# A change to a kernel

A Trainium2 kernel in raw Bass. Each change is traced through the code before it is run; then its result is given, and at the end why.

## The inputs

From the reference program:

~~~python
D_MODEL = 2048
BATCH = 1
SEQ = 256
DEPTH = 2
DEC_BATCH = 8
DEC_SEQ = 8
PAST_LEN = 2048
PAGE_SIZE = 128
N_EVEN = (DEPTH + 1) // 2
N_ODD = DEPTH // 2
ATTN_HEADS = 16
KV_HEADS = 4
HEAD_DIM = 64
GQA_GROUP = ATTN_HEADS // KV_HEADS
ATTN_WIDTH = ATTN_HEADS * HEAD_DIM
KV_WIDTH = KV_HEADS * HEAD_DIM
WINDOW = 128
HGRN_DK = 128
HGRN_DV = 128
HGRN_HEADS = (D_MODEL // 2) // HGRN_DK
HGRN_WIDTH = HGRN_HEADS * HGRN_DK
HGRN_VWIDTH = HGRN_HEADS * HGRN_DV
HGRN_CHUNK = 64
CONV_WIDTH = D_MODEL
CONV_K = 3
EVEN_IN = 2 * ATTN_WIDTH + 2 * KV_WIDTH + 2 * HGRN_WIDTH + 2 * HGRN_VWIDTH
EVEN_MIX = ATTN_WIDTH + HGRN_VWIDTH
ODD_IN = 4 * CONV_WIDTH
RMS_EPS = 1e-6
MASK_VALUE = -1e30
MIN_FORGET = 1e-20
kernel_name = 'hybrid_swa_hgrn2_shortconv_step'
_drawn_inputs = setup_inputs
def setup_inputs(seed: int = 0) -> dict:
    key = jax.random.key(seed)
    k = jax.random.split(key, 21)
    f32 = jnp.float32
    def nrm(kk, shape, scale):
        return jax.random.normal(kk, shape, f32) * scale
    return {
        'x_prompt': nrm(k[0], (BATCH, SEQ, D_MODEL), 1.0),
        'x_sample': nrm(k[1], (DEC_BATCH, DEC_SEQ, D_MODEL), 1.0),
        'cache_k': nrm(k[2], (N_EVEN, DEC_BATCH, WINDOW, KV_HEADS, HEAD_DIM), 1.0),
        'cache_v': nrm(k[3], (N_EVEN, DEC_BATCH, WINDOW, KV_HEADS, HEAD_DIM), 1.0),
        'state_hgrn': nrm(k[4], (N_EVEN, DEC_BATCH, HGRN_HEADS, HGRN_DK, HGRN_DV), 0.5),
        'state_conv': nrm(k[5], (N_ODD, DEC_BATCH, CONV_K - 1, CONV_WIDTH), 1.0),
        'c_prompt': nrm(k[6], (BATCH, D_MODEL), 1.0),
        'c_sample': nrm(k[7], (DEC_BATCH, D_MODEL), 1.0),
        'norm_w': 1.0 + nrm(k[8], (DEPTH, D_MODEL), 0.02),
        'ada_w': nrm(k[9], (DEPTH, D_MODEL, 3 * D_MODEL), 0.5 * D_MODEL ** -0.5),
        'ada_b': nrm(k[10], (DEPTH, 3 * D_MODEL), 0.02),
        'even_w_in': nrm(k[11], (N_EVEN, D_MODEL, EVEN_IN), D_MODEL ** -0.5),
        'even_w_out': nrm(k[12], (N_EVEN, EVEN_MIX, D_MODEL), EVEN_MIX ** -0.5),
        'q_norm_w': 1.0 + nrm(k[13], (N_EVEN, HEAD_DIM), 0.02),
        'k_norm_w': 1.0 + nrm(k[14], (N_EVEN, HEAD_DIM), 0.02),
        'attn_sinks': nrm(k[15], (N_EVEN, ATTN_HEADS), 0.5),
        'hgrn_lb_logits': nrm(k[16], (N_EVEN, HGRN_WIDTH), 0.5),
        'hgrn_norm_w': 1.0 + nrm(k[17], (N_EVEN, HGRN_DV), 0.02),
        'odd_w_in': nrm(k[18], (N_ODD, D_MODEL, ODD_IN), D_MODEL ** -0.5),
        'odd_conv_w': nrm(k[19], (N_ODD, CONV_K, CONV_WIDTH), CONV_K ** -0.5),
        'odd_w_out': nrm(k[20], (N_ODD, CONV_WIDTH, D_MODEL), CONV_WIDTH ** -0.5),
    }
def setup_inputs(seed=0):
    import zlib
    import numpy as np
    out = dict(_drawn_inputs(seed))
    spreads = {}
    factors = {'q_norm_w': 42.924, 'k_norm_w': 8.572, 'attn_sinks': 64.0, 'hgrn_norm_w': 24.144}
    for name, (base, spread) in spreads.items():
        noise = np.random.default_rng([zlib.crc32(name.encode()), seed]).standard_normal(out[name].shape)
        drawn = base * np.exp(spread * noise) if base else spread * noise
        out[name] = __import__('jax').numpy.asarray(drawn.astype(out[name].dtype))
    for name, factor in factors.items():
        out[name] = (out[name] * factor).astype(out[name].dtype)
    return out
~~~

## The kernel

This version passes the check below. Parts that the changes do not touch are left out, as marked.

~~~python
from contextlib import ExitStack
import concourse.bass as bass
from concourse import mybir
F32 = mybir.dt.float32
F32R = mybir.dt.float32r
ALU = mybir.AluOpType
ACT = mybir.ActivationFunctionType
AX = mybir.AxisListType
ds = bass.ds
P = 128
D = 2048
KC = D // P
SEQ, NB, NJ = 256, 8, 8
NS = NB * NJ
T = SEQ + NS
NSEQ = 1 + NB
UC = 256
QK = 4
HEADS, KVH, HD, WIN = 16, 4, 64, 128
HH, DK = 8, 128
# ... lines 21 to 24 left out
U_KV, U_Q, U_QB, U_F, U_I, U_ZA, U_ZB, U_OUT0, U_IN1, U_OUT1 = 0, 2, 6, 10, 14, 18, 22, 26, 34, 66
U_END = 74
C_Q, C_K, C_V, C_QB, C_S, C_KB, C_I, C_Z = 0, 8, 10, 12, 20, 28, 36, 44
C_END = 60
C_X0 = C_Z
C_X1 = 0
# ... lines 31 to 36 stand in the diff
    def __call__(self, ins):
        ins.then_inc(self.sem, 1)
        self.n += 1
        return ins
    def settle(self):
        self.eng.wait_ge(self.sem, self.n if self.reg is None else self.reg * self.per + self.n)
    def enter(self, reg, per):
        self.reg, self.per, self.start = reg, per, self.n
    def leave(self, times):
        assert self.n - self.start == self.per, (self.n - self.start, self.per)
        self.n = self.start + self.per * times
        self.reg = None
def hybrid_step_kernel(nc, a, o):
    ctx = ExitStack()
    def sem(name):
        return ctx.enter_context(nc.semaphore(name))
# ... lines 53 to 62 left out
    raw = sb("raw", [P, 4, QK, UC])
    wh = sb("wh", [P, 4, QK, UC], F32R)
    o_wl = at[0]
    wl = sb("wl", [P, 4, QK, UC], F32R)
    adaw2 = sb("adaw2", [P, 4, QK, UC], F32, o_wl)
    o_adaw = at[0]
    adaw = sb("adaw", [P, 4, QK, UC])
    o_h = at[0]
    hh = sb("hh", [P, KC, T], F32R)
    hl = sb("hl", [P, KC, T], F32R)
    o_acts = at[0]
    acts = sb("acts", [P, C_END, T])
# ... lines 75 to 87 left out
    cond = sb("cond", [P, KC, 32])
    mods = sb("mods", [P, 96, NSEQ])
# ... lines 90 to 102 left out
    adab = vecs[:, 0:96]
# ... lines 104 to 107 left out
    qn, kn, hn = (vecs[:, V2 + 88 + n:V2 + 89 + n] for n in range(3))
# ... lines 109 to 148 left out
    bank = [ctx.enter_context(nc.psum_tensor(f"bank{n}", [P, 512], F32)) for n in range(4)]
    pproj = ctx.enter_context(nc.psum_tensor("pproj", [P, 4, 512], F32))
    s_wq = [sem(f"w_landed{n}") for n in range(4)]
    s_aq = [sem(f"ada_landed{n}") for n in range(4)]
    s_aq2 = [sem(f"ada2_landed{n}") for n in range(4)]
    h_nrm, h_aff = sem("h_normed"), sem("h_affine")
    s_cst, s_vec, s_xin, s_cin, s_scin = (sem(x) for x in ("const_landed", "vec_landed", "x_landed", "c_landed", "sc_landed"))
    hi_ready, lo_ready, quarter_used = (sem(x) for x in ("hi_ready", "lo_ready", "quarter_used"))
    h_sq, xc_new, lb_exp = sem("squared"), sem("x1_written"), sem("lb_exp")
    hp_out = sem("prompt_state_stored")
    bank_free = [sem("bank_free0"), sem("bank_free1")]
    h_hi, h_ready, hb_ready = sem("h_hi"), sem("h_ready"), sem("hb_ready")
    ada_used, ada_out, ada_sel, mod_done = (sem(x) for x in ("ada_used", "ada_out", "ada_sel", "mod_done"))
    pool_s, dve_s, act_s = sem("pool_steps"), sem("dve_steps"), sem("act_steps")
    consts = sem("consts")
    s_tp, s_tpe = sem("start_transposed"), sem("start_evacuated")
    vecs_done = sem("vecs_done")
    csig, cond_done = sem("csig"), sem("cond_done")
# ... lines 167 to 179 left out
    g_sc, g_st, g_u, g_s, g_o, g_osq, g_sum, g_ms, g_y, g_g, g_x = (
# ... lines 181 to 185 left out
    s0_in, hs_out, g_vz = [sem(f"s0_landed{n}") for n in range(3)], sem("state_stored"), sem("hg_vz")
# ... lines 187 to 192 left out
    w_in0, w_out0 = wview(a["even_w_in"][0]), wview(a["even_w_out"][0])
    w_in1, w_out1 = wview(a["odd_w_in"][0]), wview(a["odd_w_out"][0])
# ... lines 195 to 208 stand in the diff
            return
        with eng.Fori(0, n) as i:
            for s, per in steps:
                s.enter(i, per)
            body(i)
        for s, _ in steps:
            s.leave(n)
# ... lines 216 to 232 left out
    def _(sp):
# ... lines 234 to 236 left out
        sp.dma_start(vnat2[0:32, 0, :], a["norm_w"].rearrange("l (c p) -> (l c) p", p=P)).then_inc(s_vec, 16)
        sp.dma_start(vnat2[32:80, 0, :], a["odd_conv_w"].rearrange("l i (c p) -> (l i c) p", p=P)).then_inc(s_vec, 16)
        sp.dma_start(vnat2[80:88, 0, :], a["hgrn_lb_logits"].rearrange("l (c p) -> (l c) p", p=P)).then_inc(s_vec, 16)
        for n, name in ((0, "q_norm_w"), (1, "k_norm_w")):
            for half in range(2):
                sp.dma_start(vnat2[88 + n:89 + n, 0, 64 * half:64 * half + 64], a[name]).then_inc(s_vec, 16)
        sp.dma_start(vnat2[90:91, 0, :], a["hgrn_norm_w"]).then_inc(s_vec, 16)
        sp.dma_start(scnat[:, 0, :], a["state_conv"].rearrange("l b r d -> (l b r) d")).then_inc(s_scin, 16)
        def load_ada(G, col, layer):
# ... lines 246 to 282 stand in the diff
                load_unit(U_IN1 + 4 * i + k, w_in1, part * D + i * UC)
        loop(sp, 8, in1)
# ... lines 285 to 289 left out
    def _(pool):
# ... lines 291 to 341 left out
        pool.dma_start(lmask[64:128], lmask[0:64]).then_inc(s_cst, 16)
        pool.dma_start(sinkp[:, :], a["attn_sinks"][0:1, :].partition_broadcast(P)).then_inc(s_cst, 16)
# ... lines 344 to 350 stand in the diff
        pool.dma_start(vc[:], a["cache_v"][0].rearrange("b s k d -> s b (k d)")).then_inc(cache_in, 16)
        for n, (src, dst) in enumerate((("cache_k", "ck_s"), ("cache_v", "cv_s"))):
            pool.dma_start(o[dst][0, :, 0:WIN - NJ].rearrange("b s k d -> b (s k d)"),
                           a[src][0, :, NJ:WIN].rearrange("b s k d -> b (s k d)")).then_inc(passthru, 16)
        pool.wait_ge(t_sb, 3)
        for n, (src, dp, dst) in enumerate(((knat, "ck_p", "ck_s"), (vnat, "cv_p", "cv_s"))):
# ... lines 357 to 402 left out
        pool.wait_ge(hs_out, 16 * HH)
        pool.wait_ge(hp_out, 16 * HH)
# ... lines 405 to 407 left out
    def _(pe):
        mm, tr = nc.tensor.matmul, nc.tensor.transpose
        def unit(U, par, oph, opl, opset, between=None):
            b0 = 2 * par
# ... lines 412 to 420 stand in the diff
                    between()
                pe.wait_ge(lo_ready, 4 * base + q + 1)
                pe.wait_ge(h_ready, KC * opset + QK * q + QK)
                for m in range(2):
                    for k in range(QK):
                        kk = QK * q + k
                        out = pproj[:, b0 + m, 0:T]
                        cs = slice(m * P, m * P + P)
                        mm(out, wh[:, q, k, cs], oph[:, kk, :], start=(kk == 0), stop=False)
# ... lines 430 to 444 stand in the diff
                pe.wait_ge(mod_done, G)
            for m in range(2):
                last = mm(bank[1][:, NSEQ * m:NSEQ * m + NSEQ], adas[:, m * P:m * P + P], sel[:],
                          start=True, stop=True)
            last.then_inc(ada_sel, 1)
# ... lines 450 to 459 left out
            last = tr(bank[2][:, 16 * c:16 * c + 16], scnat[:, 0, c * P:c * P + P], ident[0:16, 0:16])
# ... lines 461 to 470 stand in the diff
                pe.wait_ge(xc_act, c - 1)
            for t in range(3):
                r = P if t < 2 else NS
# ... lines 474 to 483 stand in the diff
                pe.wait_ge(xc_act, KC)
            else:
                pe.wait_ge(ss_done, KC)
            mm(bank[2][:, 0:T], ones[:], ssq, start=True, stop=True).then_inc(ss_sum, 1)
        pe.wait_ge(consts, 2)
        pe.wait_ge(xc_act, KC)
        mm(bank[3][:, 0:WIN], rep8[:], m8[:, 0, 0:WIN], start=True, stop=True).then_inc(s_tp, 1)
# ... lines 491 to 501 stand in the diff
                pe.wait_ge(n_ms, s)
# ... lines 503 to 530 stand in the diff
            if j >= 3:
                pe.wait_ge(j_max, j - 2)
            ps = sc_ps[j % 3]
            if j < HEADS:
                kv, rows = j // 4, slice(64 * (j % 2), 64 * (j % 2) + 64)
# ... lines 536 to 564 left out
        def outputs(j):
# ... lines 566 to 569 left out
            if j < HEADS:
                kv = j // 4
# ... lines 572 to 596 left out
        for t, ps in enumerate((bank[0], bank[1], pproj[:, 3, :])):
# ... lines 598 to 603 left out
        for j in range(20):
# ... lines 605 to 609 left out
            if j >= 1:
# ... lines 611 to 618 stand in the diff
        def hgrn_scores(h):
# ... lines 620 to 631 left out
            kk, qq = acts[:, C_KB + h, :], acts[:, C_QB + h, :]
# ... lines 633 to 712 left out
        def spread_roots():
            pe.wait_ge(rsel, 1)
            pe.wait_ge(g_nt, 1)
            for h in range(HH):
                if h >= 2:
                    pe.wait_ge(g_y, h - 1)
                g = slice(32 * (h % 4), 32 * (h % 4) + 32)
                mm(bank[h % 2][:, 0:T], blk[g, :], orow[g, T * (h // 4):T * (h // 4) + T], start=True, stop=True)\
# ... lines 721 to 734 stand in the diff
            ada_select(40 + i)
# ... lines 736 to 750 left out
        def out1(i):
            first = isinstance(i, int) and i == 0
# ... lines 753 to 762 left out
    def _(act):
        A = nc.scalar.activation
        st = Steps(act, act_s)
        def split_hi(U, q):
            act.wait_ge(s_wq[q], 16 * U + 16)
            if not isinstance(U, int) or U > 0:
                act.wait_ge(quarter_used, 4 * U + q - 3)
            A(wh[:, q], raw[:, q], ACT.Copy).then_inc(hi_ready, 1)
        def around(U, evac, last=False):
            if not last:
                for q in range(3):
                    split_hi(U + 1, q)
            if evac:
                act.wait_ge(quarter_used, 4 * U + 4)
                act.wait_ge(hi_ready, 4 * U + 7)
# ... lines 778 to 783 stand in the diff
                act.wait_ge(ada_sel, G)
            A(adas[:], bank[0][:, 0:UC], ACT.Copy).then_inc(ada_out, 1)
        act.wait_ge(s_tp, 1)
        A(soft[:, 0:KC * NSEQ], bank[0][:, 0:KC * NSEQ], ACT.Sigmoid).then_inc(csig, 1)
        act.wait_ge(s_tp, 2)
# ... lines 789 to 796 stand in the diff
            if c >= 2:
                act.wait_ge(sqr, c)
# ... lines 799 to 806 stand in the diff
        A(smask[:, WIN:WIN + 512], bank[3][:, 0:512], ACT.Copy).then_inc(s_tpe, 1)
# ... lines 808 to 814 left out
        def modulate(layer, j, par):
            n = KC // 2 * layer + j + 1
            h = hbs[par]
            act.wait_ge(h_nrm, n)
            for e in range(2):
                sh = mods[:, ds(48 * layer + 2 * j + e, 1), 0:1].rearrange("p c s -> p (c s)")
                s1c = s1[:, ds(2 * j + e, 1), 0:1].rearrange("p c s -> p (c s)")
                last = A(h[:, e, 0:SEQ], h[:, e, 0:SEQ], ACT.Identity, bias=sh, scale=s1c)
            last.then_inc(h_aff, 1)
            act.wait_ge(hb_ready, n)
            act.wait_ge(h_aff, n)
            A(hh[:, ds(2 * j, 2), :], h, ACT.Copy).then_inc(h_hi, 1)
        def head_squares(x, s):
            if not (isinstance(s, int) and s == 0):
                act.wait_ge(n_q, s)
            A(soft[:, 0:2 * T].rearrange("p (m t) -> p m t", m=2), x, ACT.Square).then_inc(n_sq, 1)
        def head_rsqrt(s):
            act.wait_ge(n_ms, s + 1)
            act_y = soft[:, 2 * T:4 * T]
            rsqrt(act_y, soft[:, 0:2 * T]).then_inc(n_y, 1)
        nc.scalar.preload_act_table_set("natural_log_exp_and_others")
# ... lines 836 to 868 stand in the diff
                            act.wait_ge(g_f, n + 1)
                            A(acts[:, ds(C_S + 2 * n, 2), :], acts[:, ds(C_S + 2 * n, 2), :], ACT.Ln, scale=16.0)\
                                .then_inc(g_ln, 1)
                        elif name == "f":
                            A(acts[:, ds(C_S + 4 * i + 2 * p, 2), :], ps, ACT.Sigmoid)
# ... lines 874 to 889 stand in the diff
            hbuf, half = hbufs[h % 2], 4 * SEQ
# ... lines 891 to 908 left out
        for t, ps in enumerate((bank[0], bank[1], pproj[:, 3, :])):
# ... lines 910 to 953 left out
        for h in range(HH):
# ... lines 955 to 974 left out
            A(om[g, h // 4, :], pproj[g, 3, 0:T], ACT.Copy).then_inc(g_ms, 1)
# ... lines 976 to 978 left out
        for c in range(HH, KC):
            act.wait_ge(g_y, c - HH + 1)
            A(hh[:, c, :], acts[:, C_Z + c, :], ACT.Copy).then_inc(h_hi, 1)
# ... lines 982 to 992 stand in the diff
        def in1(i):
            ada_evac(40 + i)
            for k in range(4):
                U = U_IN1 + 4 * i + k
# ... lines 997 to 1003 stand in the diff
                        A(sz, ps, ACT.Sigmoid).then_inc(e_z, 1)
                around(U, evac)
                if k == 3:
                    for m in range(2):
                        act.wait_ge(e_y, 2 * i + m + 1)
                        A(yh[:, ds(2 * i + m, 1), :], gc[:, m:m + 1, :], ACT.Copy).then_inc(e_yh, 1)
# ... lines 1010 to 1020 left out
        def out1(i):
            first, last = (isinstance(i, int) and i == n for n in (0, 3))
# ... lines 1023 to 1036 left out
    def _(dve):
        V = nc.vector
        st = Steps(dve, dve_s)
        tt, tsc, stt = V.tensor_tensor, V.tensor_scalar, V.scalar_tensor_tensor
        def split_lo(U, q):
            dve.wait_ge(hi_ready, 4 * U + q + 1)
            tt(wl[:, q], raw[:, q], wh[:, q].bitcast(F32), ALU.subtract).then_inc(lo_ready, 1)
        def around(U, evac, last=False):
# ... lines 1045 to 1047 left out
            if evac:
                dve.wait_ge(quarter_used, 4 * U + 4)
                if not last:
                    dve.wait_ge(lo_ready, 4 * U + 7)
# ... lines 1052 to 1057 stand in the diff
               adab[:, ds(2 * G, 2)][:, :, None].to_broadcast([P, 2, NSEQ]), ALU.add).then_inc(mod_done, 1)
        def seqs(ap):
            return ap.rearrange("p (b j) -> p b j", j=NJ)
        dve.wait_ge(csig, 1)
        dve.wait_ge(consts, 1)
        tt(cond[:, :, 0:NSEQ], bank[0][:, 0:KC * NSEQ].rearrange("p (c s) -> p c s", c=KC),
# ... lines 1064 to 1079 stand in the diff
            st(stt(t, t, -0.5, m, ALU.mult, ALU.mult))
            st.settle()
            return stt(y, t, 1.5, y, ALU.add, ALU.mult)
        def token_norm(layer):
            dve.wait_ge(ss_sum, layer + 1)
            tsc(hb[:, 0, :], bank[2][:, 0:T], 1.0 / D, EPS, ALU.mult, ALU.add).then_inc(ms_ready, 1)
# ... lines 1086 to 1088 left out
        def scales(layer, j, n):
            return st(stt(s1[:, ds(j, n), :], mods[:, ds(48 * layer + 16 + j, n), :], 1.0,
                          nw[:, ds(16 * layer + j, n)][:, :, None].to_broadcast([P, n, NSEQ]), ALU.add, ALU.mult))
        def modulate(layer, j, par, cx):
            n = KC // 2 * layer + j + 1
            h = hbs[par]
            tt(h, acts[:, ds(cx + 2 * j, 2), :], rstd[:, None, :].to_broadcast([P, 2, T]), ALU.mult).then_inc(h_nrm, 1)
            dve.wait_ge(h_nrm, n)
            hs = h[:, :, SEQ:T].rearrange("p c (b j) -> p c b j", j=NJ)
            s1c = s1[:, ds(2 * j, 2), 1:NSEQ][:, :, :, None].to_broadcast([P, 2, NB, NJ])
            sh = mods[:, ds(48 * layer + 2 * j, 2), 1:NSEQ][:, :, :, None].to_broadcast([P, 2, NB, NJ])
            st(tt(hs, hs, s1c, ALU.mult))
            st.settle()
            tt(hs, hs, sh, ALU.add).then_inc(hb_ready, 1)
        def low_part(layer, j, par):
            dve.wait_ge(h_hi, KC // 2 * layer + KC * layer + j + 1)
            tt(hl[:, ds(2 * j, 2), :], hbs[par], hh[:, ds(2 * j, 2), :].bitcast(F32), ALU.subtract).then_inc(h_ready, 2)
# ... lines 1106 to 1109 left out
        st(tt(lb[:, 1, :], lb[:, 1, :], lb[:, 2, :], ALU.mult))
        st.settle()
        st(tt(lb[:, 2, :], lb[:, 1, :], lb[:, 1, :], ALU.subtract))
# ... lines 1113 to 1133 stand in the diff
                last = tsc(soft[:, m * T:m * T + T], bank[2 + m][:, 0:T], 1.0 / HD, EPS, ALU.mult, ALU.add)
            last.then_inc(n_ms, 1)
            dve.wait_ge(n_y, s + 1)
            y = soft[:, 2 * T:4 * T]
            st(newton(y, soft[:, 0:2 * T], norm[:, 2 * T:4 * T]))
            st.settle()
            stt(x, x, w, y.rearrange("p (m t) -> p m t", m=2), ALU.mult, ALU.mult).then_inc(n_q, 1)
        def forget(n):
# ... lines 1142 to 1151 left out
            st.settle()
            for m in range(2):
                last = V.tensor_tensor_scan(s2[:, m, :], rmask[:], lnf[:, m, :], 0.0, ALU.mult, ALU.add)
# ... lines 1155 to 1160 stand in the diff
                    U = U0 + 2 * i + p
                    evac = None
                    if name in ("za", "zb"):
                        def evac():
                            dve.wait_ge(z_sig, U - U_ZA + 1)
                            dve.wait_ge(stored, 16)
                            tt(acts[:, ds(C_Z + 2 * (U0 - U_ZA) + 4 * i + 2 * p, 2), :], pproj[:, 2 * p:2 * p + 2, 0:T],
                               hb, ALU.mult).then_inc(bank_free[p], 1)
                    if name == "i":
                        def evac():
# ... lines 1171 to 1183 stand in the diff
            b, kd = acts[:, C_S + h, :], hbuf[:, O_KD:O_B]
            for n, (base, width, lv) in enumerate(SPANS):
# ... lines 1186 to 1200 left out
        def weighted(h):
# ... lines 1202 to 1204 left out
            kk, qq = acts[:, C_KB + h, :], acts[:, C_QB + h, :]
# ... lines 1206 to 1368 left out
        def out0(i):
            for p in range(2):
                def evac():
                    residual(i, p, 32, xc_new, acts[:, ds(C_X1 + 4 * i + 2 * p, 2), :])
                    dve.wait_ge(h_sq, KC + 2 * i + p + 1)
                    for m in range(2):
# ... lines 1375 to 1381 stand in the diff
            if j >= 2:
                dve.wait_ge(h_ready, 2 * KC + 2 * j - 2)
            modulate(1, j, j % 2, C_X1)
# ... lines 1385 to 1388 left out
        def in1(i):
            for k in range(4):
                U = U_IN1 + 4 * i + k
                ps = pproj[:, 2 * (k % 2):2 * (k % 2) + 2, 0:T]
                def evac():
                    if k == 0:
                        for m in range(2):
# ... lines 1396 to 1408 stand in the diff
                            V.tensor_copy(cl[:, 0:2], cin[:, m, 256:258])
                            V.tensor_copy(cl[:, 2:18].rearrange("p (b r) -> p b r", r=2), cs[:, :, 8:10]).then_inc(e_cs, 1)
# ... lines 1411 to 1419 left out
                    elif k == 2:
                        for m in range(2):
                            tt(gc[:, m, 0:SEQ], ps[:, m, 0:SEQ], cv[:, m, 0:SEQ], ALU.mult)
# ... lines 1423 to 1433 stand in the diff
                if k == 3:
                    for m in range(2):
                        dve.wait_ge(e_yh, 2 * i + m + 1)
                        tt(yl[:, ds(2 * i + m, 1), :], gc[:, m:m + 1, :], yh[:, ds(2 * i + m, 1), :].bitcast(F32),
                           ALU.subtract).then_inc(h_ready, 1)
# ... lines 1439 to 1468 left out
~~~

## The check

Each version is built for the chip and then run in the instruction-level simulator with its race detector on. The run must end, and the outputs must be finite and agree with the reference within bounds. A version can fail by a data race, a semaphore race, a deadlock, NaN or inf, wrong values, a read of memory that it has not written, or a refusal by the build. The simulator fills memory that was never written with NaN and refuses most reads of bytes that still belong to an earlier tile. The race detector takes semaphore waits and drains, with what follows from them, as order. Queue order serves between TensorE's matmuls and transposes, except in the row-tile case below; on another engine it does not order a compute instruction's write after an earlier compute instruction's read, whatever the distance. It also counts as data races, when nothing orders them, two engines on one PSUM bank and 32-partition quadrant, reads included; two matmuls from different row tiles of one tiling mode into one bank and quadrant; and two Pool instructions in which different Q7 cores both read or both write the same 16 partitions, the cores being counted from each operand's start partition. A wait on an engine's compute instruction covers its earlier compute instructions. Most reads of SBUF or PSUM bytes last written under another tensor's name are refused, padding included.

## Change 1, to the kernel above

~~~diff
--- before.py
+++ after.py
@@ -31,6 +31,11 @@
 C_Y = 20
 C_IN = 0
 GA = 16
+NA = 8
+NE = 4 * NA
+BOFF = 2 * NA - NA // 2
+ADA_COL = [g // 2 + 8 * (g % 2) for g in range(GA)]
+ADA_AT = [0, 3, 6, 8, 10, 12, 14, 16, 16]
 class Steps:
     def __init__(self, eng, sem):
         self.eng, self.sem, self.n, self.reg, self.per = eng, sem, 0, None, 0
@@ -195,14 +200,16 @@
     w_ada = [wview(a["ada_w"][n]) for n in range(2)]
     B = UC
     phases = [
-        ("kv", U_KV, 1, w_in0, lambda i: 4 * B, 0, None),
-        ("q", U_Q, 2, w_in0, lambda i: 2 * i * B, 0, 16),
-        ("qb", U_QB, 2, w_in0, lambda i: 10 * B + 2 * i * B, 0, 20),
-        ("f", U_F, 2, w_in0, lambda i: 14 * B + 2 * i * B, 0, 24),
-        ("i", U_I, 2, w_in0, lambda i: 18 * B + 2 * i * B, 0, 28),
-        ("za", U_ZA, 2, w_in0, lambda i: 6 * B + 2 * i * B, 0, 32),
-        ("zb", U_ZB, 2, w_in0, lambda i: 22 * B + 2 * i * B, 0, 36),
+        ("qb", U_QB + 2, 1, w_in0, lambda i: 12 * B, 0, 16),
+        ("f", U_F, 2, w_in0, lambda i: 14 * B + 2 * i * B, 0, 18),
+        ("i", U_I, 2, w_in0, lambda i: 18 * B + 2 * i * B, 0, 22),
+        ("za", U_ZA, 2, w_in0, lambda i: 6 * B + 2 * i * B, 0, 26),
+        ("zb", U_ZB, 2, w_in0, lambda i: 22 * B + 2 * i * B, 0, 30),
     ]
+    early = [(C_K, 4 * B, 1.0), (C_V, 5 * B, 1.0)] + [(C_Q + 2 * n, n * B, 1.0) for n in range(4)] + [
+        (C_QB + 2 * n, (10 + n) * B, float(DK) ** -0.5) for n in range(2)]
+    def ada_done(j):
+        return [g for g in range(4) if ADA_AT[j] < 4 * g + 4 <= ADA_AT[j + 1]]
     def loop(eng, n, body, *steps):
         if n == 1:
             body(0)
@@ -246,37 +253,56 @@
             for s in range(4):
                 sp.wait_ge(ada_used, 4 * G - 3 + s)
                 sp.dma_start(adaw[:, s], w_ada[layer][:, QK * s:QK * s + QK, ds(col, UC)]).then_inc(s_aq[s], 16)
-        def load_ada_pair(i):
-            for e, (buf, landed) in enumerate(((adaw, s_aq), (adaw2, s_aq2))):
-                for s in range(4):
-                    if not (isinstance(i, int) and i == 0):
-                        sp.wait_ge(ada_used, 8 * i + 4 * e - 7 + s)
-                    sp.dma_start(buf[:, s], w_ada[0][:, QK * s:QK * s + QK, ds((2 * i + e) * UC, UC)])\
-                        .then_inc(landed[s], 16)
+        def load_ada_chunk(cc):
+            G, s = divmod(cc, 4)
+            if G in (2, 3, 4):
+                sp.wait_ge(ada_used, 4 * (G - 2) + s + 1)
+            elif G > 4:
+                sp.wait_ge(ada_used, 4 * (G - 1) + s + 1)
+            buf, landed = (adaw2, s_aq2) if G in (1, 3) else (adaw, s_aq)
+            sp.dma_start(buf[:, s], w_ada[0][:, QK * s:QK * s + QK, ds(ADA_COL[G] * UC, UC)]).then_inc(landed[s], 16)
+        def load_early(n):
+            u, kq = n % NA, n // NA
+            if n >= 4:
+                sp.wait_ge(lo_ready, n - 3)
+            sp.dma_start(raw[:, n % 4], w_in0[:, QK * kq:QK * kq + QK, ds(early[u][1], UC)]).then_inc(s_wq[n % 4], 16)
         def load_unit(U, w, col, wait=True):
             for q in range(4):
                 if wait:
                     sp.wait_ge(lo_ready, 4 * U + q - 3)
                 sp.dma_start(raw[:, q], w[:, QK * q:QK * q + QK, ds(col, UC)]).then_inc(s_wq[q], 16)
-        load_ada_pair(0)
         for t in range(2):
             sp.dma_start(xnat[:, t, :], a["x_prompt"][0, t * P:(t + 1) * P, :]).then_inc(s_xin, 16)
         sp.dma_start(xnat[0:NS, 2, :], a["x_sample"].rearrange("b j d -> (b j) d")).then_inc(s_xin, 16)
-        with sp.Fori(1, GA // 2) as i:
-            load_ada_pair(i)
+        for cc in range(16):
+            load_ada_chunk(cc)
+        for n in range(NE):
+            if n < NE - NA:
+                for cc in range(ADA_AT[n % NA], ADA_AT[n % NA + 1]):
+                    load_ada_chunk(16 * (n // NA + 1) + cc)
+            load_early(n)
         for name, U0, n, w, col, _, G0 in phases:
             def body(i):
                 for p in range(2):
                     U = U0 + 2 * i + p
                     if G0 is not None:
-                        g = G0 if G0 < 24 else G0 - 24
-                        load_ada(G0 + 2 * i + p, (g + 2 * i + p) * UC, G0 // 24)
-                    load_unit(U, w, col(i) + p * UC, name != "kv" or p > 0)
-            loop(sp, n, body)
+                        G = G0 + 2 * i + p
+                        load_ada(G, G % 24 * UC, G // 24)
+                    load_unit(U, w, col(i) + p * UC)
+            for i in range(n):
+                body(i)
         def out0(i):
             for p in range(2):
                 load_unit(U_OUT0 + 2 * i + p, w_out0, (2 * i + p) * UC)
-        loop(sp, 4, out0)
+                if not (isinstance(i, int) and 2 * i + p in (0, 7)):
+                    load_ada(33 + 2 * i + p, (9 + 2 * i + p) * UC, 1)
+        sp.wait_ge(g_o, 6 * HH)
+        sp.wait_ge(hp_out, 16 * HH)
+        sp.wait_ge(hs_out, 16 * HH)
+        out0(0)
+        with sp.Fori(1, 3) as i:
+            out0(i)
+        out0(3)
         def in1(i):
             load_ada(40 + i, (16 + i) * UC, 1)
             for k, part in enumerate((0, 1, 2, 3)):
@@ -344,7 +370,7 @@
         with nc.allow_non_contiguous_dma("128 sink values, once"):
             pool.dma_start(sinks[:, :], a["attn_sinks"][0, :][:, None].to_broadcast([HEADS, NJ])).then_inc(s_cst, 16)
         pool.wait_ge(xc_act, KC)
-        pool.wait_ge(quarter_used, 8)
+        pool.wait_ge(quarter_used, NE)
         pool.dma_start(xspill, acts[:, C_X0:C_X0 + KC, :].rearrange("p c t -> p (c t)")).then_inc(stored, 16)
         pool.wait_ge(quarter_used, 4 * U_OUT0)
         pool.dma_start(ckn[:], a["cache_k"][0].rearrange("b s k d -> s b (k d)")).then_inc(cache_in, 16)
@@ -412,9 +438,9 @@
             first = not isinstance(U, int) or U >= 2
             if first:
                 if isinstance(U, int):
-                    pe.wait_ge(bank_free[par], U // 2)
+                    pe.wait_ge(bank_free[par], BOFF + U // 2)
                 else:
-                    pe.wait_ge(bank_free[par], U[0])
+                    pe.wait_ge(bank_free[par], U[0] + BOFF)
             base = U if isinstance(U, int) else U[1]
             for q in range(4):
                 if q == 2 and between:
@@ -430,15 +456,43 @@
                         mm(out, wh[:, q, k, cs], opl[:, kk, :], start=False, stop=False)
                         last = mm(out, wl[:, q, k, cs], oph[:, kk, :], start=False, stop=(kk == KC - 1))
                 last.then_inc(quarter_used, 1)
-        def ada_accumulate(G, landed, first=False, buf=adaw, sems=s_aq):
-            if not first:
-                pe.wait_ge(ada_out, G)
+        def ada_accumulate(G):
+            pe.wait_ge(ada_out, G)
             for s in range(4):
-                pe.wait_ge(sems[s], landed)
+                pe.wait_ge(s_aq[s], 16 * (G - 1))
                 for j in range(4):
-                    last = mm(bank[0][32 * j:32 * j + 32, 0:UC], cond[:, QK * s + j, :], buf[:, s, j, :],
+                    last = mm(bank[0][32 * j:32 * j + 32, 0:UC], cond[:, QK * s + j, :], adaw[:, s, j, :],
                               start=(s == 0), stop=(s == 3), skip_group_check=True)
                 last.then_inc(ada_used, 1)
+        def ada_chunk(cc):
+            G, s = divmod(cc, 4)
+            if G and s == 0:
+                pe.wait_ge(ada_out, G)
+            buf = adaw2 if G in (1, 3) else adaw
+            pe.wait_ge(s_aq2[s] if G in (1, 3) else s_aq[s], 16 * (1 + G // 2) if G < 4 else 16 * (G - 1))
+            for j in range(4):
+                last = mm(bank[0][32 * j:32 * j + 32, 0:UC], cond[:, QK * s + j, :], buf[:, s, j, :],
+                          start=(s == 0), stop=(s == 3), skip_group_check=True)
+            last.then_inc(ada_used, 1)
+        def ada_first(G):
+            for s in range(4):
+                ada_chunk(4 * G + s)
+        def early_quarter(n):
+            u, kq = n % NA, n // NA
+            if n >= 2:
+                pe.wait_ge(bank_free[n % 2], n // 2)
+            pe.wait_ge(lo_ready, n + 1)
+            for m in range(2):
+                out = pproj[:, 2 * (n % 2) + m, 0:T]
+                cs = slice(m * P, m * P + P)
+                for k in range(QK):
+                    kk = QK * kq + k
+                    if m == 0 and k % 2 == 0:
+                        pe.wait_ge(h_ready, kk + 2)
+                    mm(out, wh[:, n % 4, k, cs], hh[:, kk, :], start=(k == 0), stop=False)
+                    mm(out, wh[:, n % 4, k, cs], hl[:, kk, :], start=False, stop=False)
+                    last = mm(out, wl[:, n % 4, k, cs], hh[:, kk, :], start=False, stop=(k == QK - 1))
+            last.then_inc(quarter_used, 1)
         def ada_select(G, first=False):
             pe.wait_ge(ada_out, G + 1)
             if not first:
@@ -461,10 +515,8 @@
         last.then_inc(s_tp, 1)
         pe.wait_ge(cond_done, 1)
         pe.wait_ge(s_tpe, 3)
-        ada_accumulate(0, 16, True)
-        ada_select(0, True)
-        ada_accumulate(1, 16, buf=adaw2, sems=s_aq2)
-        ada_select(1)
+        pe.wait_ge(cond_done, 1)
+        pe.wait_ge(s_tpe, 3)
         pe.wait_ge(s_xin, 48)
         for c in range(KC):
             if c >= 2:
@@ -474,10 +526,9 @@
                 last = tr(bank[2 + c % 2][:, t * P:t * P + r], xnat[0:r, t, c * P:c * P + P], ident[0:r, 0:r])
             last.then_inc(s_tp, 1)
             if c == KC // 2 - 1:
-                ada_accumulate(2, 32)
-                ada_select(2)
-        ada_accumulate(3, 32, buf=adaw2, sems=s_aq2)
-        ada_select(3)
+                ada_first(0)
+        ada_select(0, True)
+        ada_first(1)
         def norm_sum(layer):
             if layer == 0:
                 pe.wait_ge(sqr, KC + 1)
@@ -491,11 +542,11 @@
         pe.wait_ge(s_tpe, 4)
         mm(bank[3][:, 0:512], rep8[:], m8[:, 0, WIN:WIN + 512], start=True, stop=True).then_inc(s_tp, 1)
         norm_sum(0)
-        with pe.Fori(2, GA // 2) as i:
-            ada_accumulate(2 * i, 16 * i + 16)
-            ada_select(2 * i)
-            ada_accumulate(2 * i + 1, 16 * i + 16, buf=adaw2, sems=s_aq2)
-            ada_select(2 * i + 1)
+        ada_select(1)
+        ada_first(2)
+        ada_select(2)
+        ada_first(3)
+        ada_select(3)
         def head_sums(s):
             pe.wait_ge(n_sq, s + 1)
             if not (isinstance(s, int) and s == 0):
@@ -503,28 +554,34 @@
             for m in range(2):
                 last = mm(bank[2 + m][:, 0:T], blk[:], soft[:, m * T:m * T + T], start=True, stop=True)
             last.then_inc(n_sum, 1)
+        for n in range(NE):
+            if n < NE - NA:
+                sg, jn = n // NA + 1, n % NA
+                for cc in range(ADA_AT[jn], ADA_AT[jn + 1]):
+                    ada_chunk(16 * sg + cc)
+            early_quarter(n)
+            if n < NE - NA:
+                for g in ada_done(n % NA):
+                    ada_select(4 * (n // NA + 1) + g)
+            if n in (26, 28, 30):
+                head_sums((n - 26) // 2)
         for name, U0, n, w, col, opset, G0 in phases:
             def body(i):
                 for p in range(2):
-                    if G0 is not None:
-                        ada_accumulate(G0 + 2 * i + p, 16 * (G0 + 2 * i + p - GA // 2 + 1))
-                    if isinstance(i, int):
-                        unit(U0 + 2 * i + p, p, hh, hl, opset)
-                    else:
-                        unit((i + U0 // 2, i * 2 + U0 + p), p, hh, hl, opset)
-                    if G0 is not None:
-                        ada_select(G0 + 2 * i + p)
+                    U = U0 + 2 * i + p
+                    ada_accumulate(G0 + 2 * i + p)
+                    unit(U, p, hh, hl, opset)
+                    ada_select(G0 + 2 * i + p)
                     if name == "qb":
-                        head_sums(2 * i + p + 1)
-            loop(pe, n, body)
-            if name == "q":
-                head_sums(0)
+                        head_sums(p + 3)
+            for i in range(n):
+                body(i)
         sc_ps = [bank[2], bank[3], pproj[:, 0, :]]
         pt_ps = [bank[0], pproj[:, 2, :]]
         o_ps = [bank[1], pproj[:, 3, :]]
-        pe.wait_ge(bank_free[0], U_OUT0 // 2)
-        pe.wait_ge(bank_free[1], U_OUT0 // 2)
-        pe.wait_ge(mod_done, 40)
+        pe.wait_ge(bank_free[0], BOFF + U_OUT0 // 2)
+        pe.wait_ge(bank_free[1], BOFF + U_OUT0 // 2)
+        pe.wait_ge(mod_done, 34)
         pe.wait_ge(n_q, 5)
         pe.wait_ge(k_sw, 1)
         def scores(j):
@@ -611,8 +668,8 @@
                 outputs(j - 1)
         outputs(19)
         pe.wait_ge(j_g, 20)
-        pe.wait_ge(bank_free[0], U_OUT0 // 2)
-        pe.wait_ge(bank_free[1], U_OUT0 // 2)
+        pe.wait_ge(bank_free[0], BOFF + U_OUT0 // 2)
+        pe.wait_ge(bank_free[1], BOFF + U_OUT0 // 2)
         def square_sum(h):
             pe.wait_ge(g_osq, h + 1)
             mm(pproj[:, 3, 0:T], ones[:], osq[:], start=True, stop=True).then_inc(g_sum, 1)
@@ -721,14 +778,21 @@
                     .then_inc(g_xb, 1)
         def out0(i):
             for p in range(2):
-                first = isinstance(i, int) and p == 0
+                extra = not (isinstance(i, int) and 2 * i + p in (0, 7))
+                first = isinstance(i, int) and 2 * i + p == 0
+                if extra:
+                    pe.wait_ge(g_y, HH)
+                    ada_accumulate(33 + 2 * i + p)
                 unit((i + U_OUT0 // 2, i * 2 + U_OUT0 + p), p, hh, hl, 1, spread_roots if first else None)
+                if extra:
+                    ada_select(33 + 2 * i + p)
         out0(0)
-        with pe.Fori(1, 4) as i:
+        with pe.Fori(1, 3) as i:
             out0(i)
+        out0(3)
         norm_sum(1)
         def in1(i):
-            ada_accumulate(40 + i, 16 * (41 - GA // 2 + i))
+            ada_accumulate(40 + i)
             for k in range(4):
                 U = U_IN1 + 4 * i + k
                 unit((i * 2 + (U_IN1 + k) // 2, U), k % 2, hh, hl, 2)
@@ -778,6 +842,16 @@
                 evac()
             if not last:
                 split_hi(U + 1, 3)
+        def split_early(n):
+            act.wait_ge(s_wq[n % 4], 16 * (n // 4) + 16)
+            if n >= 4:
+                act.wait_ge(quarter_used, n - 3)
+            A(wh[:, n % 4], raw[:, n % 4], ACT.Copy).then_inc(hi_ready, 1)
+        def first_partial(n):
+            act.wait_ge(quarter_used, n + 1)
+            c, _, scale = early[n]
+            A(acts[:, c:c + 2, :], pproj[:, 2 * (n % 2):2 * (n % 2) + 2, 0:T], ACT.Copy, scale=scale)\
+                .then_inc(bank_free[n % 2], 1)
         def ada_evac(G, first=False):
             act.wait_ge(ada_used, 4 * G + 4)
             if not first:
@@ -789,8 +863,6 @@
         A(vecs[:, 0:187], bank[1][:, 0:187], ACT.Copy).then_inc(vecs_done, 1)
         act.wait_ge(s_tp, 3)
         A(sct[:], bank[2][:, 0:256].rearrange("p (c r) -> p c r", c=KC), ACT.Copy).then_inc(s_tpe, 3)
-        ada_evac(0, True)
-        ada_evac(1)
         for c in range(KC):
             act.wait_ge(s_tp, 4 + c)
             ps = bank[2 + c % 2][:, 0:T]
@@ -799,8 +871,8 @@
             A(xsq[:, c % 2, :], ps, ACT.Square).then_inc(h_sq, 1)
             A(acts[:, C_X0 + c, :], ps, ACT.Copy).then_inc(xc_act, 1)
             if c == KC // 2 - 1:
-                ada_evac(2)
-        ada_evac(3)
+                ada_evac(0, True)
+        ada_evac(1)
         act.wait_ge(s_tp, 4 + KC)
         A(smask[:, 0:WIN], bank[3][:, 0:WIN], ACT.Copy).then_inc(s_tpe, 1)
         act.wait_ge(s_tp, 5 + KC)
@@ -836,33 +908,43 @@
         token_rsqrt(0)
         act.wait_ge(lb_exp, 1)
         A(lb[:, 1, :], lb[:, 0, :], ACT.Exp).then_inc(lb_exp, 1)
-        with act.Fori(2, GA // 4) as i:
-            ada_evac(2 * i)
-            ada_evac(2 * i + 1)
-        with act.Fori(GA // 4, GA // 2) as i:
-            for e in range(2):
-                ada_evac(2 * i + e)
-                modulate(0, 2 * i + e - GA // 2, e)
-        for q in range(4):
-            split_hi(0, q)
+        ada_evac(2)
+        modulate(0, 0, 0)
+        ada_evac(3)
+        modulate(0, 1, 1)
+        for n in range(3):
+            split_early(n)
+        for n in range(NE):
+            sg, jn = n // NA + 1, n % NA
+            if 1 <= n <= NA:
+                first_partial(n - 1)
+            if n < NE - NA:
+                for g in ada_done(jn):
+                    ada_evac(4 * sg + g)
+                if jn % 4 == 3:
+                    modulate(0, 2 * sg + jn // 4, jn // 4)
+            split_early(n + 3)
+            if n in (26, 28, 30):
+                x = {26: C_K, 28: C_Q, 30: C_Q + 2}[n]
+                act.wait_ge(bank_free[n // 30], 14 - (n == 26))
+                head_squares(acts[:, x:x + 2, :], (n - 26) // 2)
+            if n in (27, 29, 31):
+                head_rsqrt((n - 27) // 2)
+        split_early(NE + 3)
         for name, U0, n, w, col, opset, G0 in phases:
             def body(i):
                 for p in range(2):
                     U = U0 + 2 * i + p
-                    if G0 is not None:
-                        ada_evac(G0 + 2 * i + p)
+                    ada_evac(G0 + 2 * i + p)
                     if name == "qb":
-                        head_squares(acts[:, ds(C_Q + 4 * i + 2 * p, 2), :], 2 * i + p + 1)
+                        act.wait_ge(bank_free[p], 15)
+                        head_squares(acts[:, C_Q + 4 + 2 * p:C_Q + 6 + 2 * p, :], p + 3)
                     ps = pproj[:, 2 * p:2 * p + 2, 0:T]
                     def store(c, scale=1.0):
                         A(acts[:, ds(c + 4 * i + 2 * p, 2), :], ps, ACT.Copy, scale=scale).then_inc(bank_free[p], 1)
                     def evac():
-                        if name == "kv":
-                            A(acts[:, C_K + 2 * p:C_K + 2 * p + 2, :], ps, ACT.Copy).then_inc(bank_free[p], 1)
-                        elif name == "q":
-                            store(C_Q)
-                        elif name == "qb":
-                            store(C_QB, float(DK) ** -0.5)
+                        if name == "qb":
+                            store(C_QB + 4, float(DK) ** -0.5)
                         elif name == "i":
                             store(C_I)
                             n = 2 * i + p
@@ -874,16 +956,13 @@
                             A(acts[:, ds(C_KB + 4 * i + 2 * p, 2), :], ps, ACT.Sigmoid, scale=-1.0)\
                                 .then_inc(bank_free[p], 1)
                         else:
-                            act.wait_ge(bank_free[1 - p], i + U0 // 2 + p)
+                            act.wait_ge(bank_free[1 - p], BOFF + i + U0 // 2 + p)
                             A(hb, ps, ACT.Sigmoid).then_inc(z_sig, 1)
                         if name == "qb":
-                            head_rsqrt(2 * i + p + 1)
+                            head_rsqrt(p + 3)
                     around(U, evac)
-            loop(act, n, body, *(((st, 2),) if name == "qb" else ()))
-            if name == "kv":
-                head_squares(acts[:, C_K:C_K + 2, :], 0)
-            if name == "q":
-                head_rsqrt(0)
+            for i in range(n):
+                body(i)
         nc.scalar.preload_act_table_set("natural_log_exp_and_others")
         def decays(h):
             act.wait_ge(g_d, 2 * h + 1)
@@ -982,11 +1061,16 @@
         def out0(i):
             for p in range(2):
                 U = U_OUT0 + 2 * i + p
+                if not (isinstance(i, int) and 2 * i + p in (0, 7)):
+                    ada_evac(33 + 2 * i + p)
                 def evac():
                     act.wait_ge(xc_new, 2 * i + p + 1)
                     A(hb, acts[:, ds(C_X1 + 4 * i + 2 * p, 2), :], ACT.Square).then_inc(h_sq, 1)
                 around(U, evac)
-        loop(act, 4, out0)
+        out0(0)
+        with act.Fori(1, 3) as i:
+            out0(i)
+        out0(3)
         token_rsqrt(1)
         for j in range(KC // 2):
             modulate(1, j, j % 2)
@@ -997,7 +1081,7 @@
                 ps = pproj[:, 2 * (k % 2):2 * (k % 2) + 2, 0:T]
                 def evac():
                     if k == 0:
-                        act.wait_ge(bank_free[1], U_IN1 // 2 + 2 * i - 1)
+                        act.wait_ge(bank_free[1], BOFF + U_IN1 // 2 + 2 * i - 1)
                         A(u_sb, ps, ACT.Copy).then_inc(bank_free[0], 1)
                     elif k == 3:
                         act.wait_ge(h_ready, 3 * KC + 2 * i)
@@ -1052,6 +1136,25 @@
                 evac()
             if not last:
                 split_lo(U + 1, 3)
+        def split_early(n):
+            dve.wait_ge(hi_ready, n + 1)
+            if n < 4:
+                dve.wait_ge(ada_used, 16)
+            tt(wl[:, n % 4], raw[:, n % 4], wh[:, n % 4].bitcast(F32), ALU.subtract).then_inc(lo_ready, 1)
+        def add_partial(n):
+            dve.wait_ge(quarter_used, n + 1)
+            c, _, scale = early[n % NA]
+            dst, ps = acts[:, c:c + 2, :], pproj[:, 2 * (n % 2):2 * (n % 2) + 2, 0:T]
+            if scale == 1.0:
+                last = tt(dst, ps, dst, ALU.add)
+            else:
+                last = stt(dst, ps, scale, dst, ALU.mult, ALU.add)
+            last.then_inc(bank_free[n % 2], 1)
+        def mod_first(G):
+            dve.wait_ge(ada_sel, G + 1)
+            c = 2 * ADA_COL[G]
+            tt(mods[:, c:c + 2, :], bank[1][:, 0:2 * NSEQ].rearrange("p (m s) -> p m s", m=2),
+               adab[:, c:c + 2][:, :, None].to_broadcast([P, 2, NSEQ]), ALU.add).then_inc(mod_done, 1)
         def mod_out(G):
             dve.wait_ge(ada_sel, G + 1)
             tt(mods[:, ds(2 * G, 2), :], bank[1][:, 0:2 * NSEQ].rearrange("p (m s) -> p m s", m=2),
@@ -1064,16 +1167,12 @@
            soft[:, 0:KC * NSEQ].rearrange("p (c s) -> p c s", c=KC), ALU.mult).then_inc(cond_done, 1)
         dve.wait_ge(vecs_done, 1)
         tt(lb[:, 0, :], lbl, lbl, ALU.subtract).then_inc(lb_exp, 1)
-        mod_out(0)
-        mod_out(1)
         V.memset(ssq, 0.0).then_inc(sqr, 1)
         for c in range(KC):
             dve.wait_ge(h_sq, c + 1)
             dve.wait_ge(sqr, c + 1)
             tt(ssq, ssq, xsq[:, c % 2, :], ALU.add).then_inc(sqr, 1)
-            if c == KC // 2 - 1:
-                mod_out(2)
-        mod_out(3)
+        mod_first(0)
         def newton(y, m, t):
             st(tt(t, y, y, ALU.mult))
             st.settle()
@@ -1113,21 +1212,18 @@
         st.settle()
         st(tsc(lb[:, 3, :], lb[:, 2, :], -1.0, 1.0, ALU.mult, ALU.add))
         st.settle()
-        with dve.Fori(2, GA // 4) as i:
-            mod_out(2 * i)
-            mod_out(2 * i + 1)
-        with dve.Fori(GA // 4, GA // 2) as i:
-            st.enter(i - GA // 4, 4)
-            for e in range(2):
-                mod_out(2 * i + e)
-                dve.wait_ge(mod_done, 2 * i + e + 1)
-                scales(0, 2 * (2 * i + e - GA // 2), 2)
-                st.settle()
-                modulate(0, 2 * i + e - GA // 2, e, C_X0)
-                low_part(0, 2 * i + e - GA // 2, e)
-        st.leave(GA // 4)
-        for q in range(4):
-            split_lo(0, q)
+        def first_pair(j):
+            dve.wait_ge(mod_done, 2 * j + 2)
+            scales(0, 2 * j, 2)
+            st.settle()
+            modulate(0, j, j % 2, C_X0)
+        mod_first(1)
+        first_pair(0)
+        mod_first(2)
+        low_part(0, 0, 0)
+        mod_first(3)
+        first_pair(1)
+        low_part(0, 1, 1)
         def head_norm(s, x, w):
             dve.wait_ge(n_sum, s + 1)
             for m in range(2):
@@ -1155,6 +1251,25 @@
             st(last)
             st.settle()
         dve.wait_ge(s_cst, 48)
+        for n in range(3):
+            split_early(n)
+        for n in range(NE):
+            sg, jn = n // NA + 1, n % NA
+            if n > NA:
+                add_partial(n - 1)
+            if n < NE - NA:
+                for g in ada_done(jn - 1) if jn else ():
+                    mod_first(4 * sg + g)
+                if jn % 4 == 3:
+                    first_pair(2 * sg + jn // 4)
+            split_early(n + 3)
+            if n < NE - NA and jn % 4 == 3:
+                low_part(0, 2 * sg + jn // 4, jn // 4)
+            if n in (27, 29, 31):
+                x, w = {27: (C_K, kn), 29: (C_Q, qn), 31: (C_Q + 2, qn)}[n]
+                head_norm((n - 27) // 2, acts[:, x:x + 2, :], w)
+        add_partial(NE - 1)
+        split_early(NE + 3)
         for name, U0, n, w, col, opset, G0 in phases:
             def body(i):
                 for p in range(2):
@@ -1171,13 +1286,11 @@
                             forget(2 * i + p)
                     if name == "qb":
                         def evac():
-                            head_norm(2 * i + p + 1, acts[:, ds(C_Q + 4 * i + 2 * p, 2), :], qn)
+                            head_norm(p + 3, acts[:, C_Q + 4 + 2 * p:C_Q + 6 + 2 * p, :], qn)
                     around(U, evac)
-                    if G0 is not None:
-                        mod_out(G0 + 2 * i + p)
-            loop(dve, n, body, *(((st, {"qb": 6, "i": 8}[name]),) if name in ("qb", "i") else ()))
-            if name == "q":
-                head_norm(0, acts[:, C_K:C_K + 2, :], kn)
+                    mod_out(G0 + 2 * i + p)
+            for i in range(n):
+                body(i)
         SPANS = ((0, SEQ, LEVELS), (NL * SEQ, NS, LEVELS[3:]))
         def exponents(h):
             hbuf = hbufs[h % 2]
@@ -1375,7 +1488,14 @@
                         tt(ssq, ssq, hb[:, m, :], ALU.add).then_inc(ss_done, 1)
                         dve.wait_ge(ss_done, 4 * i + 2 * p + m + 1)
                 around(U_OUT0 + 2 * i + p, evac)
-        loop(dve, 4, out0, (st, 4))
+                if not (isinstance(i, int) and 2 * i + p in (0, 7)):
+                    mod_out(33 + 2 * i + p)
+        out0(0)
+        with dve.Fori(1, 3) as i:
+            st.enter(i - 1, 4)
+            out0(i)
+        st.leave(2)
+        out0(3)
         scales(1, 0, KC)
         token_norm(1)
         for j in range(KC // 2):
@@ -1396,13 +1516,13 @@
                             V.tensor_copy(cin[:, m, 258:338].rearrange("p (b c) -> p b c", c=10)[:, :, 0:2],
                                           sct[:, ds(2 * i + m, 1), :].rearrange("p c (b r) -> p (c b) r", r=2))
                     elif k == 1:
-                        dve.wait_ge(bank_free[0], 2 * i + U_IN1 // 2 + 1)
+                        dve.wait_ge(bank_free[0], 2 * i + BOFF + U_IN1 // 2 + 1)
                         tt(cin[:, :, 2:258], ps[:, :, 0:SEQ], u_sb[:, :, 0:SEQ], ALU.mult)
                         for m in range(2):
                             cs = cin[:, m, 258:338].rearrange("p (b c) -> p b c", c=10)
                             last = tt(cs[:, :, 2:10], seqs(ps[:, m, SEQ:T]), seqs(u_sb[:, m, SEQ:T]), ALU.mult)
                         last.then_inc(bank_free[1], 1)
-                        dve.wait_ge(bank_free[1], 2 * i + U_IN1 // 2 + 1)
+                        dve.wait_ge(bank_free[1], 2 * i + BOFF + U_IN1 // 2 + 1)
                         for m in range(2):
                             cs = cin[:, m, 258:338].rearrange("p (b c) -> p b c", c=10)
                             cl = cst[:, m, :]
@@ -1423,11 +1543,11 @@
                             cs = cv[:, m, 256:336].rearrange("p (b c) -> p b c", c=10)
                             last = tt(seqs(gc[:, m, SEQ:T]), seqs(ps[:, m, SEQ:T]), cs[:, :, 2:10], ALU.mult)
                         last.then_inc(bank_free[0], 1)
-                        dve.wait_ge(bank_free[0], 2 * i + U_IN1 // 2 + 2)
+                        dve.wait_ge(bank_free[0], 2 * i + BOFF + U_IN1 // 2 + 2)
                     else:
                         dve.wait_ge(e_z, i + 1)
                         tt(sz, sz, ps, ALU.mult).then_inc(bank_free[1], 1)
-                        dve.wait_ge(bank_free[1], 2 * i + U_IN1 // 2 + 2)
+                        dve.wait_ge(bank_free[1], 2 * i + BOFF + U_IN1 // 2 + 2)
                         for m in range(2):
                             tt(gc[:, m, :], gc[:, m, :], sz[:, m, :], ALU.mult).then_inc(e_y, 1)
                 around(U, evac)
~~~

### Trace

1. The diff hunk by hunk.
 - Constants: NA=8, NE=32, BOFF=12, ADA_COL, ADA_AT. Phases start at unit 8, with an `early` list of eight column pairs.
 - SP: chunked ada loads (`adaw`, `adaw2`), `load_early` into `raw`, unrolled phases, ada groups 34 to 39 moved into `out0`, and three new waits before it.
 - Pool: the spill waits `quarter_used` 32.
 - PE: bank_free thresholds gain BOFF. `ada_chunk` uses bank[0], `early_quarter` uses pproj, and head sums (bank[2], bank[3]) are interleaved.
 - ACT: `split_early`, `first_partial`, interleaved `ada_evac`, `modulate` and head work, and a reshaped `out0`.
 - DVE: `split_early`, `add_partial`, `mod_first`, `first_pair`, head norms, `out0`, and shifted thresholds in `in1`.

2. Constants. U_KV, U_Q, U_QB, U_F are 0, 2, 6, 10, so the new qb phase begins at U=8. Early work frees each pproj half 16 times, and `BOFF + U // 2` is 12+4 = 16 at U=8. `lo_ready` for unit 8 is 33 after 32 early quarters. At U=25 the earlier frees of half 1 are 16 plus U = 9..23 (8), which is 24 = 12+12. These counts agree.
 ADA groups: phases take 16..33, `out0` takes 34..39, `in1` takes 40..47. `s_aq` reaches 48 at G=4 (groups 0, 2, 4), equal to `16 * (G - 1)`. `in1` at G=40 needs 624 = 16*39. Closed.

3. Is `adaw2` safe against `wl`, which lies at the same offset? `split_early` for n<4 waits `ada_used` 16, which follows group 3's last matmul, and group 3 is the last user of `adaw2`. Closed by `if n < 4: dve.wait_ge(ada_used, 16)`.

4. Partial sums. `first_partial(0)` on ACT writes acts[0:2] and frees half 0. PE quarter 8 waits `bank_free[0]` 4, and DVE `add_partial(8)` waits `quarter_used` 9. The read-modify-write is therefore ordered behind ACT's write. For n=16, PE waits `bank_free[0]` 8, which includes DVE's own n=8 increment, so DVE's read of its own earlier result is ordered too. The increments by ACT and then DVE on one semaphore are separated by the same chain.

5. Head squares. K is complete at `add_partial(24)`, the 13th free of half 0, and ACT waits `bank_free[0]` 14-1 = 13. At n=28 it waits 14 (`add_partial(26)`). At n=30 it waits `bank_free[1]` 14 (`add_partial(27)`). Phase qb waits 15 (n=28, n=29). Right.

6. DVE reuse of `hbs`. `first_pair(2)` overwrites `hbs[0]`, which `low_part(0,0,0)` read. Between them stand `scales` and `st.settle()`, a wait on a later DVE instruction, which covers the earlier read. Closed.

7. The start of the early loop, with SP against PE against ACT. ADA_AT = [0, 3, 6, 8, 10, 12, 14, 16, 16]. SP issues:
 - n=0: chunks 16, 17, 18, then `load_early(0)`.
 - n=1: chunks 19, 20, 21, then `load_early(1)`.
 - n=2: chunks 22, 23, then `load_early(2)`.
 - n=3: chunks 24, 25, then `load_early(3)`.
 Waits for G>4 are `sp.wait_ge(ada_used, 4 * (G - 1) + s + 1)`. Chunk 20 (G=5, s=0) needs 17, chunk 21 needs 18, chunk 22 needs 19, chunk 23 needs 20, and chunk 24 (G=6, s=0) needs 21.

8. Who brings `ada_used` to 21? PE's chunks 0..15 give 16. PE n=0 uses chunks 16..18, giving 19, and then runs `early_quarter(0)`, which needs `lo_ready` 1 and `h_ready`. Those come from ACT `split_early(0)`, its DVE partner and `low_part`, all issued before the loops. PE n=1 uses chunk 19, giving 20. Chunk 20 starts a group: `if G and s == 0: pe.wait_ge(ada_out, G)`, that is `ada_out` 5. Only ACT's evacuation of group 4 supplies the fifth.

9. When does ACT evacuate group 4? `ada_done(0)` tests 0 < 4 <= 3 and is empty. `ada_done(1)` tests 3 < 4 <= 6 and gives g=0. So `ada_evac(4)` is issued at ACT's n=1. Before that, ACT's n=0 ends with `split_early(n + 3)`, which is `split_early(3)`: `act.wait_ge(s_wq[3], 16)`. The three splits before the loop cover only 0, 1 and 2. The first increment of `s_wq[3]` is `load_early(3)`.

10. Can SP reach `load_early(3)`? It stands behind chunk 24, which waits `ada_used` 21.
 - SP: chunk 24 waits for PE's use of chunk 20.
 - PE: chunk 20 waits `ada_out` 5.
 - ACT: `ada_evac(4)` lies after `split_early(3)`, which waits for `load_early(3)`.
 - SP: `load_early(3)` lies after chunk 24.
 Each engine takes its waits in program order, so the cycle is closed. Could some other instruction raise `ada_used`? Only `ada_chunk` and `ada_accumulate` do, both on PE, and the latter comes after the early loop. Could `ada_out` reach 5 otherwise? ACT issues `ada_evac` 0..3 before the loop, which gives 4. No schedule escapes.

11. The tail, for a second place. SP now runs `sp.wait_ge(g_o, 6 * HH)` and waits on `hp_out` and `hs_out` before loading unit 26. ACT's last phase call `around(25, evac)` has no `last`, so it runs `split_hi(26, 0)`, which waits `s_wq[0]` 432. Units 0..25 give 416. The `evac` that raises `z_sig` to 8 comes after that split, DVE's free of half 1 needs this `z_sig`, and PE needs `bank_free[1]` 25 before attention and HGRN. The state stores counted by `hs_out` need HGRN results. The lines that increment `g_o` and `hs_out` are left out, but PE's HGRN work is behind that wait. This looks like a second cycle, one that the run would not reach.

12. Remaining places. `out0` brackets groups 34..39 alike on SP, PE, ACT and DVE (2i+p not 0 or 7). Whether `adaw` shares bytes with HGRN buffers is in left-out lines. No earlier race stands in the printed lines: bank[0] is reused only after `ada_out`, and bank[1] goes through `ada_select`, whose wait lines are partly left out.

13. Weighing. The cycle of step 10 is met first, near the third early load, and holds on every schedule. Step 11 adds a later one. The forecast is a deadlock: SP on `ada_used` 21, PE on `ada_out` 5, ACT on `s_wq[3]` 16.

Verdict before the run: it deadlocks (chance of passing: 2 in 100).

### Result

The version deadlocked.

~~~text
DeadlockException: Deadlock detected!
simulate(): machine quiescent with 7 timeline(s) still parked — deadlock:
  Core 0: ACT waits for SP, SP waits for PE, PE waits for ACT.
  The program has branches, so an instruction said to be still to come may never run.
  Core 0: ACT is stuck at I-8357 (Activation, kernel.py:849): w_landed3 (Sem103) is 0 and must be >= 16. SP I-171 (DMACopy, kernel.py:268) would add 16, but comes 2 instructions after I-168, where SP is stuck; 37 more instructions would add to it.
  Core 0: SP is stuck at I-168 (DMACopy, kernel.py:263): ada_used (Sem131) is 20 and must be >= 21. PE I-1636 (Matmult, kernel.py:474) would add 1, but comes 4 instructions after I-1632, where PE is stuck; 135 more instructions would add to it.
  Core 0: PE is stuck at I-1632 (EventSemaphore, just before kernel.py:474): ada_out (Sem132) is 4 and must be >= 5. ACT I-8362 (Activation, kernel.py:859) would add 1, but comes 3 instructions after I-8357, where ACT is stuck; 34 more instructions would add to it.
  Core 0: PL is stuck at I-1199 (DMACopy, kernel.py:374): quarter_used (Sem121) is 1 and must be >= 32. PE I-1668 (Matmult, kernel.py:494) would add 1, but comes 33 instructions after I-1632, where PE is stuck; 166 more instructions would add to it.
  Core 0: DVE is stuck at I-10060 (EventSemaphore, just before kernel.py:1143): hi_ready (Sem119) is 3 and must be >= 4. ACT I-8357 (Activation, kernel.py:849) would add 1, but ACT is stuck at it; 164 more instructions would add to it.
~~~

## Trying a fix

Step 10: ACT at w_landed3 0 of 16, SP at ada_used 20 of 21, PE at ada_out 4 of 5. Early loads must lead the chunks by one turn. Step 11's cycle hides behind it: unit 26 must load before the HGRN waits, which only group 34 needs.

~~~diff
--- before.py
+++ after.py
@@ -281,5 +281,8 @@
                 for cc in range(ADA_AT[n % NA], ADA_AT[n % NA + 1]):
                     load_ada_chunk(16 * (n // NA + 1) + cc)
-            load_early(n)
+            if n == 0:
+                load_early(0)
+            if n + 1 < NE:
+                load_early(n + 1)
         for name, U0, n, w, col, _, G0 in phases:
             def body(i):
@@ -296,8 +299,9 @@
                 load_unit(U_OUT0 + 2 * i + p, w_out0, (2 * i + p) * UC)
                 if not (isinstance(i, int) and 2 * i + p in (0, 7)):
+                    if isinstance(i, int) and i == 0:
+                        sp.wait_ge(g_o, 6 * HH)
+                        sp.wait_ge(hp_out, 16 * HH)
+                        sp.wait_ge(hs_out, 16 * HH)
                     load_ada(33 + 2 * i + p, (9 + 2 * i + p) * UC, 1)
-        sp.wait_ge(g_o, 6 * HH)
-        sp.wait_ge(hp_out, 16 * HH)
-        sp.wait_ge(hs_out, 16 * HH)
         out0(0)
         with sp.Fori(1, 3) as i:
~~~

`load_early(3)` now precedes chunk 24, and `load_early(10)` precedes the chunk that needs quarter 8. Units 26 and 27 load before the HGRN waits, so `around(25)` and `around(26)` find their data. Every load count stays the same. The risks are left-out lines: storage shared with `raw` or `adaw`, and the total of `g_o`. The printed counts agree, so a pass is somewhat more likely than not. Chance of passing: 66 in 100.

The patched version passed the check.

The pass shows that the patched version meets neither ring; that the second one existed was traced and not run. The second hunk moves the unchanged HGRN waits and no run tested it alone; the patched version was not run on a chip. It cures the fault and gives up no printed part of the change. "must lead the chunks by one turn" says more than the run shows, which tried this lead alone. "which only group 34 needs" guesses at left-out storage: groups 35 to 39 load into `adaw` behind those waits too.

## Why change 1 failed

Each engine meets its waits in program order, so a load must not be queued behind a wait that can end only once that load has been used. The rule comes from the code and the message. Before the change SP queued no ada chunks of groups 0 to 15 between weight loads, and no HGRN wait before `out0`. A chip would hang too: the Trainium skill's page on debugging hangs names an unsatisfiable set of semaphore waits as a cause.

The trace in hindsight. The forecast of the deadlock was right, and steps 7 to 10 decided it.

Step 12 is false in "bank[0] is reused only after `ada_out`". Group 0 takes the bank after `cond_done` 1 (`if G and s == 0` skips the wait). After `spread_roots` has written `bank[h % 2]`, group 34 finds `ada_out` 34 already met, and it is `pe.wait_ge(g_y, HH)` that holds it back. It is also false that the wait lines of `ada_select` are partly left out: `ada_out` G + 1 stands in the diff and `mod_done` G in the listing.

Step 4 names the wrong place: `early[0]` is `C_K`, which is 8, so `first_partial(0)` writes `acts[:, 8:10]` and not acts[0:2]. Its argument about order does not depend on this.

Step 11's second cycle recounts: eight early loads plus units 8 to 25 give 26 × 16 = 416 against 432. No run showed it, and it leans on left-out lines for `g_o` and `hs_out`. The patched version does not have it, since the loads of units 26 and 27 now come before those waits. The pass shows no race on `adaw` in the patched version; it does not show which buffers share its bytes, which step 12 left open.

To carry over. When a load stream is interleaved with a second stream on one queue, compare how far ahead the consumer's splits run with how far ahead the loads are issued, and follow each wait between them through the first trips.
